# A change to a kernel

A Trainium2 kernel in raw Bass. Each change is traced through the code before it is run; then its result is given, and at the end why.

## The inputs

From the reference program:

~~~python
D_MODEL = 1024
BATCH = 1
SEQ = 2048
DEPTH = 1
CHUNK = 64
Q_BLOCK = 128
EPS = 1e-6
N_HEADS_A = 8
N_KV_A = 2
HEAD_DIM = 64
ROT_DIM = HEAD_DIM // 4
ROPE_THETA = 500000.0
N_IDX_HEADS = 8
IDX_DIM = 32
IDX_ROT_DIM = IDX_DIM // 4
TOPK_MAX = 256
WIDTH_A = N_HEADS_A * HEAD_DIM
POOL_WINDOWS = (2, 4, 8, 16)
N_POOL_GROUPS = 4
POOL_GROUP_DIM = 128
WIDTH_B = N_POOL_GROUPS * POOL_GROUP_DIM
N_BRANCHES = 2
SPLIT_SIZES = (
    WIDTH_A,
    N_KV_A * HEAD_DIM,
    N_KV_A * HEAD_DIM,
    N_IDX_HEADS * IDX_DIM,
    IDX_DIM,
    N_IDX_HEADS,
    WIDTH_A,
    WIDTH_B,
    WIDTH_B,
    N_BRANCHES * D_MODEL,
)
D_IN = int(sum(SPLIT_SIZES))
SPLIT_POINTS = [int(s) for s in np.cumsum(SPLIT_SIZES)[:-1]]
N_Q_HEADS = 8
N_KV_HEADS = 2
GQ = N_Q_HEADS // N_KV_HEADS
WINDOW = 128
BLOCK = 128
ROPE_THETA_2 = 10000.0
D_A = N_Q_HEADS * HEAD_DIM
D_KV = N_KV_HEADS * HEAD_DIM
CHUNK_2 = 128
N_GROUPS = 4
D_B = D_MODEL // 2
GROUP_W = D_B // N_GROUPS
NEG = -1e30
def setup_inputs(seed=0):
    out = dict(first_inputs(seed))
    for name, value in second_inputs(seed + 1).items():
        if name != "x":
            out[name + "_2"] = value
    return out
def setup_inputs(seed=0):
    import zlib
    import numpy as np
    out = dict(_drawn_inputs(seed))
    spreads = {}
    factors = {'norm_g': 5.422,
     'merge_bias': 8.0,
     'q_norm_g': 8.0,
     'k_norm_g': 8.0,
     'g_post_2': 33.744,
     'sinks_2': 200.0,
     'ln_v_g_2': 64.0,
     'ln_v_b_2': 200.0,
     'b_ada_2': 8.0,
     'g_pre_2': 8.0,
     'b_s_2': 33.89,
     'w_proj_a_2': 6.49}
    for name, (base, spread) in spreads.items():
        noise = np.random.default_rng([zlib.crc32(name.encode()), seed]).standard_normal(out[name].shape)
        drawn = base * np.exp(spread * noise) if base else spread * noise
        out[name] = __import__('jax').numpy.asarray(drawn.astype(out[name].dtype))
    for name, factor in factors.items():
        out[name] = (out[name] * factor).astype(out[name].dtype)
    return out
~~~

## The kernel

This version passes the check below. Parts that the changes do not touch are left out, as marked.

~~~python
from contextlib import ExitStack
import numpy as np
import concourse.bass as bass
from concourse import mybir
ALU = mybir.AluOpType
ACT = mybir.ActivationFunctionType
F32 = mybir.dt.float32
F32R = mybir.dt.float32r
BF16 = mybir.dt.bfloat16
F16 = mybir.dt.float16
I32 = mybir.dt.int32
U32 = mybir.dt.uint32
AX = mybir.AxisListType.X
DS = bass.ds
P = 128
SEQ = 2048
D = 1024
T = SEQ // P
KD = D // P
BANK = 512
# ... lines 21 to 36 left out
Q2, K2, V2, ZA2, UB2, VB2, ZB2, GA2 = 0, 512, 640, 768, 1280, 1792, 2304, 2816
# ... lines 38 to 43 left out
    for theta, half in FREQS:
        out.append(np.float32(theta) ** (-np.arange(half, dtype=np.float32) / np.float32(half)))
    return [float(v) for v in np.concatenate(out)]
class Counter:
    def __init__(self, eng, sem, base=0):
        self.eng, self.sem, self.base, self.n = eng, sem, base, 0
    def __call__(self, ins):
        ins.then_inc(self.sem, 1)
        self.n += 1
        self.eng.wait_ge(self.sem, self.base + self.n)
def f32(ap):
    return ap.bitcast(F32)
# ... lines 56 to 62 left out
def constants(c, sb, sem):
# ... lines 64 to 91 left out
    def rows_waited(eng):
        eng.wait_ge(rows_loaded, 16 * 7)
# ... lines 94 to 117 left out
    def angles(dve):
# ... lines 119 to 137 left out
        nc.vector.sem_inc(ang_ready, 1)
# ... lines 139 to 156 left out
def modulation(c, sb, ps, sem):
# ... lines 158 to 167 left out
    col = ps("col", [P, BANK])
    gate = ps("gate", [P, 2, BANK])
    c_loaded, w_loaded, w_free = sem("c_loaded"), [sem("wada_even"), sem("wada_odd")], sem("wada_free")
# ... lines 171 to 178 left out
    def load_chunk(sp, n):
        if n >= 2:
            sp.wait_ge(w_free, n - 1)
        sp.dma_start(wada[:, n % 2, :, :], c.w_ada_2[0, :, n * BANK:(n + 1) * BANK].rearrange("(k p) n -> p k n", p=P)
                     ).then_inc(w_loaded[n % 2], 16)
# ... lines 184 to 189 left out
    def product(pe, n):
        if n == 0:
            pe.wait_ge(c_ready, 1)
        pe.wait_ge(w_loaded[n % 2], 16 * (n // 2 + 1))
        if n < 4:
            for j in range(4):
                for k in range(KD):
                    last = nc.tensor.matmul(col[:, 4 * n + j:4 * n + j + 1], wada[:, n % 2, k, j * P:(j + 1) * P],
# ... lines 198 to 203 left out
    def combine(dve):
        step = Counter(dve, ada_chain)
        dve.wait_ge(w_free, CHUNKS_ADA)
        step(nc.vector.tensor_tensor(bada[:], bada[:], col[:, 0:2 * KD], ALU.add))
        nc.vector.tensor_copy(c.ada_b[:], bada[:, 0:KD])
        nc.vector.scalar_tensor_tensor(out=c.ada_a[:], in0=bada[:, KD:2 * KD], scalar=1.0, in1=gpre[:], op0=ALU.add, op1=ALU.mult)
# ... lines 210 to 216 stand in the diff
        for offset, stage in stages:
            t = u - offset
            if 0 <= t < T:
                stage(t, t % 2, t // 2)
    for u in range(first):
        step(u)
        if u == 1 and weights:
            weights()
        if u == 2 and later:
            later()
    if eng is not None:
        with eng.Fori(0, turns) as i:
            for u in (first, first + 1):
                for offset, stage in stages:
                    t = u - offset
                    stage(i * 2 + t, t % 2, i + t // 2)
    else:
        for u in range(first, first + 2 * turns):
# ... lines 235 to 240 stand in the diff
    sb, ps, sem = c.alloc(stack, "t2" if second else "t1")
    x_dram = c.x1 if second else c.x
    w_dram = c.w_in_2 if second else c.w_in
    hT_dram = c.hT
# ... lines 245 to 248 left out
        half = HD // 2
    else:
        pieces = [(0, 0, 3 * THIRD)]
        banks = [(b * THIRD, b * BANK, THIRD) for b in range(3)]
# ... lines 253 to 258 stand in the diff
    w_lo = sb("w_lo", [P, KD, width], F32R)
    x_in = sb("x_in", [P, 2, D], F32)
    xs = sb("xs", [P, 2, D], F32)
# ... lines 262 to 265 left out
    hT = sb("hT_slot", [P, 2, 2, KD, P], F32R)
# ... lines 267 to 296 left out
    w_loaded = [sem(f"w_loaded{k}") for k in range(KD)]
    w_hi_done, w_lo_done = sem("w_hi"), sem("w_lo")
    setup, setup_dve, setup_pe = sem("setup"), sem("setup_dve"), sem("setup_pe")
    x_loaded = [sem("x_even"), sem("x_odd")]
    h_stored, out_stored = [sem("hs_even"), sem("hs_odd")], [sem("os_even"), sem("os_odd")]
    v_stored = [sem("vs_even"), sem("vs_odd")]
    names = ["ss_done", "ms_done", "rms_done", "xs_done", "xT_done", "h_done", "hi_done", "lo_done", "proj_done", "pj_done",
             "msh_done", "qn_done", "pack_hi", "lo_dve", "lo_pool", "turned_a", "turned_b", "out_act_a", "out_dve_a",
             "out_dve_b"]
    names += ["mean_done", "var_done", "vr_done", "vn_done", "vnhi_done"] if second else \
        ["sq_done", "ssh_done", "rh_done", "out_act_b"]
    s = {n: sem(n) for n in names}
# ... lines 309 to 314 stand in the diff
        eng.wait_ge(s[name], t + 1 + SEED - depth)
    def cos(t, lo, n, heads):
        return spread(c.cos[:].rearrange("p t f -> p (t f)")[:, DS(t * NF + lo, n)], 1, heads)
    def sin(t, lo, n, heads):
        return spread(c.sin[:].rearrange("p t f -> p (t f)")[:, DS(t * NF + lo, n)], 1, heads)
    def rotate(step, x, tmp, t, lo, n, heads):
        a, b = x[:, :, 0:n], x[:, :, n:2 * n]
        cs, sn = cos(t, lo, n, heads), sin(t, lo, n, heads)
# ... lines 323 to 326 left out
        nc.vector.tensor_tensor(a, tmp[:, 0], tmp[:, 1], ALU.subtract)
# ... lines 328 to 332 left out
    with nc.Block() as block:
        @block.sync
        def _(sp):
# ... lines 336 to 350 left out
            for k in range(KD):
                for src, dst, n in pieces:
                    sp.dma_start(w_raw[:, k, dst:dst + n],
                                 w_dram[0, k * P:(k + 1) * P, src:src + n]).then_inc(w_loaded[k], 16)
# ... lines 355 to 363 left out
            def store_h(t, slot, used):
                sp.wait_ge(s["lo_done"], t + 1 + SEED)
                sp.dma_start(hT_dram[:, :, :, DS(t * P, P)].rearrange("j k p t -> p j k t"),
                             f32(hT[:, slot])).then_inc(h_stored[slot], 16)
            def store_v(t, slot, used):
# ... lines 369 to 376 left out
            def store_turned(t, slot, used):
# ... lines 378 to 388 left out
                else:
                    sp.dma_start(c.kiT[:, DS(row, P)], f32(kiT[:, slot])).then_inc(out_stored[slot], 16)
# ... lines 391 to 398 stand in the diff
                sp.wait_ge(h_stored[slot], 16 * T // 2)
                sp.wait_ge(v_stored[slot], 16 * T // 2)
                sp.wait_ge(out_stored[slot], 16 * STORES * T // 2)
        @block.gpsimd
        def _(pool):
            for name in names:
                nc.gpsimd.sem_inc(s[name], SEED)
# ... lines 406 to 445 left out
            def pack_low(t, slot, used):
# ... lines 447 to 450 left out
                for g in range(NKV):
                    last = nc.gpsimd.tensor_tensor(k_pack[:, g, 1], spread(qn[:, slot, NH + g, :], 1, 2), f32(k_pack[:, g, 0]),
                                                   ALU.subtract)
                last.then_inc(s["lo_pool"], 1)
            if second:
                pipeline(pool, [(SCALE, inverse_norm), (H, h_low), (PACK, pack_low), (HEADS, head_norms)], setup_masks)
            else:
                pipeline(pool, [(SCALE, inverse_norm), (HEADS, head_norms), (H, h_low), (PACK, pack_low)], setup_masks)
        @block.scalar
        def _(act):
            def split_weights():
                for k in range(KD):
                    act.wait_ge(w_loaded[k], 16 * len(pieces))
                    nc.scalar.activation(w_hi[:, k, :], w_raw[:, k, :], ACT.Copy).then_inc(w_hi_done, 1)
            def setup_high():
                if second:
                    act.wait_ge(setup_pe, 1)
# ... lines 468 to 473 stand in the diff
                reuse(act, "xT_done", t, 2)
                nc.scalar.activation(xs[:, slot, :], x_in[:, slot, :], ACT.Square, scale=D ** -0.5, accum_out=ss[:, slot:slot + 1]
                                     ).then_inc(s["ss_done"], 1)
            def h_high(t, slot, used):
                done(act, "h_done", t)
                reuse(act, "proj_done", t, 2)
                if not (isinstance(used, int) and used == 0):
                    act.wait_ge(h_stored[slot], used * 16)
                nc.scalar.activation(hT[:, slot, 0], h32[:], ACT.Copy).then_inc(s["hi_done"], 1)
            def projected(t, slot, used):
                done(act, "proj_done", t)
# ... lines 485 to 495 left out
            def head_squares(t, slot, used):
# ... lines 497 to 507 left out
            def pack_high(t, slot, used):
# ... lines 509 to 520 left out
                if not second:
                    qi = pj[:, slot, QI1:KI1].rearrange("p (h w) -> p h w", h=IH)
                    nc.scalar.activation(qi_pack[:, :, :, 0, :], spread(qi, 2, 2), ACT.Copy)
                    last = nc.scalar.activation(ki_pack[:, 0], spread(pj[:, slot, KI1:WI1], 1, 2), ACT.Copy)
                last.then_inc(s["pack_hi"], 1)
            def spatial_high(t, slot, used):
                done(act, "vn_done", t)
                reuse(act, "turned_b", t, 1)
                nc.scalar.activation(vn[:, 0], gv[:], ACT.Copy).then_inc(s["vnhi_done"], 1)
            def turned_q(t, slot, used):
                done(act, "turned_a", t)
                if not (isinstance(used, int) and used == 0):
                    act.wait_ge(out_stored[slot], used * 16 * STORES)
                nc.scalar.activation(qT[:, slot], pk_ps[:, 0:NH, :], ACT.Copy).then_inc(s["out_act_a"], 1)
            def turned_qi(t, slot, used):
                done(act, "turned_b", t)
# ... lines 537 to 543 stand in the diff
        @block.vector
        def _(dve):
            if not second:
                frequencies(dve)
            def split_weights():
                for k in range(KD):
                    dve.wait_ge(w_hi_done, k + 1)
                    nc.vector.tensor_tensor(w_lo[:, k, :], w_raw[:, k, :], f32(w_hi[:, k, :]),
                                            ALU.subtract).then_inc(w_lo_done, 1)
            def setup_low():
                if second:
                    dve.wait_ge(setup_pe, 2)
                    nc.vector.tensor_tensor(wsT[:, 1], pk_ps[:, 0:4, :], f32(wsT[:, 0]), ALU.subtract).then_inc(setup_pe, 1)
# ... lines 557 to 562 stand in the diff
                reuse(dve, "xT_done", t, 2)
                nc.vector.tensor_scalar(xs[:, slot, :], x_in[:, slot, :], rms[:, slot:slot + 1], None, ALU.mult
                                        ).then_inc(s["xs_done"], 1)
            def h(t, slot, used):
                step = Counter(dve, chain_h, t * N_H)
                done(dve, "xT_done", t)
                reuse(dve, "lo_done", t, 1)
                if second:
                    step(nc.vector.tensor_tensor(h32[:], xT_ps[:], spread(c.ada_a[:], 2, P), ALU.mult))
                    nc.vector.tensor_tensor(h32[:], h32[:], spread(c.ada_b[:], 2, P), ALU.add
                                            ).then_inc(s["h_done"], 1)
                else:
                    if isinstance(t, int) and t == 0:
                        wait_gcol(dve)
                    nc.vector.tensor_tensor(h32[:], xT_ps[:], spread(c.gcol[:], 2, P), ALU.mult
                                            ).then_inc(s["h_done"], 1)
# ... lines 579 to 582 left out
            def heads(t, slot, used):
# ... lines 584 to 604 left out
                else:
# ... lines 606 to 617 left out
                    nc.vector.sem_inc(s["qn_done"], 1)
# ... lines 619 to 626 left out
            def pack_low(t, slot, used):
# ... lines 628 to 630 left out
                if second:
                    nc.vector.tensor_tensor(q_pack[:, :, 1, :], qs[:, 0:NH, :], f32(q_pack[:, :, 0, :]), ALU.subtract)
                    done(dve, "vnhi_done", t)
                    nc.vector.tensor_tensor(vn[:, 1], gv[:], f32(vn[:, 0]), ALU.subtract).then_inc(s["lo_dve"], 1)
                else:
                    nc.vector.tensor_tensor(q_pack[:, :, 1, :], qs[:, 0:NH, :], f32(q_pack[:, :, 0, :]), ALU.subtract)
                    qi3 = pj[:, slot, QI1:KI1].rearrange("p (h w) -> p h w", h=IH)
                    nc.vector.tensor_tensor(qi_pack[:, :, :, 1, :], spread(qi3, 2, 2), f32(qi_pack[:, :, :, 0, :]),
                                            ALU.subtract)
                    nc.vector.tensor_tensor(ki_pack[:, 1], spread(pj[:, slot, KI1:WI1], 1, 2), f32(ki_pack[:, 0]),
                                            ALU.subtract).then_inc(s["lo_dve"], 1)
            def turned_k(t, slot, used):
                done(dve, "turned_a", t)
# ... lines 644 to 646 left out
            def turned_rest(t, slot, used):
                done(dve, "turned_b", t)
                if second:
                    nc.vector.tensor_tensor(svT[:, slot], pk_ps[:, 0:4, :], bs_row[:], ALU.add
                                            ).then_inc(s["out_dve_b"], 1)
                else:
# ... lines 653 to 659 stand in the diff
        @block.tensor
        def _(pe):
            def turn_spatial():
# ... lines 663 to 666 left out
            def turn_x(t, slot, used):
                if not second and isinstance(t, int) and t == 0:
                    wait_ident(pe)
                done(pe, "xs_done", t)
                reuse(pe, "h_done", t, 1)
# ... lines 672 to 674 left out
            def products(t, slot, some):
                for w0, p0, n in some:
                    for k in range(KD):
                        if isinstance(t, int) and t == 0 and w0 == 0:
                            pe.wait_ge(w_lo_done, k + 1)
                        hi, lo = hT[:, slot, 0, k, :], hT[:, slot, 1, k, :]
                        o, wh, wl = pj_ps[:, p0:p0 + n], w_hi[:, k, w0:w0 + n], w_lo[:, k, w0:w0 + n]
                        nc.tensor.matmul(o, hi, wh, start=(k == 0), stop=False)
                        nc.tensor.matmul(o, hi, wl, start=False, stop=False)
                        last = nc.tensor.matmul(o, lo, wh, start=False, stop=(k == KD - 1))
                return last
            def project_first(t, slot, used):
# ... lines 687 to 689 left out
            def project_rest(t, slot, used):
                products(t, slot, banks[1:]).then_inc(s["proj_done"], 1)
                if second and isinstance(t, int) and t == 0:
                    turn_spatial()
            def turn_heads(t, slot, used):
# ... lines 695 to 708 left out
            def turn_rest(t, slot, used):
                done(pe, "out_act_a", t)
                done(pe, "out_dve_a", t)
                if second:
                    for g in range(4):
                        hi, lo = vn[:, 0, g * P:(g + 1) * P], vn[:, 1, g * P:(g + 1) * P]
                        nc.tensor.matmul(pk_ps[:, g, :], hi, wsT[:, 0, g, :], start=True, stop=False)
                        nc.tensor.matmul(pk_ps[:, g, :], hi, wsT[:, 1, g, :], start=False, stop=False)
                        last = nc.tensor.matmul(pk_ps[:, g, :], lo, wsT[:, 0, g, :], start=False, stop=True)
                else:
                    for h in range(IH):
# ... lines 720 to 726 stand in the diff
GATES = 2 * D // P
CHUNKS = STRAIGHT + GATES
BATCHES = [((15, 11, 5), (13, 9, 7, 3)), ((14, 10, 4), (12, 8, 6, 2))]
NB = 7
NACT = 3
KEYS = 1024
def phase_first(c, stack):
    nc = c.nc
    sb, ps, sem = c.alloc(stack, "p1")
    w_dram = c.w_in
    KINDS = [("z", k) for k in (0, 1, 2, 3, 8, 9, 10, 11)] + [("u", k) for k in range(4, 8)] + [("g", k) for k in range(GATES)]
    LEAD = 3
    PLACES = [(p, 0) for p in range(LEAD)] + [(p, 1) for p in range(LEAD)] + \
        [(p, g) for p in range(LEAD, CHUNKS - LEAD) for g in range(UNITS)] + \
# ... lines 741 to 743 left out
    SLOTS_W, NPR, NO = 3, 4, 4
    TRIES = 32
    TRY_OF = [30 - j for j in range(31)]
    def unit_of(n):
        half, at = divmod(n, N_HALF)
        place, g = PLACES[at]
# ... lines 750 to 753 left out
    def last_unit(m):
        return (m // CHUNKS) * N_HALF + max(a for a, (p, _) in enumerate(PLACES) if p == m % CHUNKS)
# ... lines 756 to 761 left out
    HEADS = [[(b, i, k0, min(KEYS, (i + 1) * P - k0), h) for b, i in enumerate(tiles) for k0 in range(0, (i + 1) * P, KEYS)
              for h in range(IH)] for tiles in TILES]
    N_HEADS = len(HEADS[0])
    IDX_UNITS = [(0, 15), (52, 72)]
    TRY_UNITS = [(15, 52), (72, 106)]
# ... lines 767 to 772 left out
    def slices(half, x):
        lo, hi = IDX_UNITS[half]
        return max(0, (hi - lo) * KD * (x + 1 - FROM[half]) // (N_HEADS - FROM[half]))
    def beside_head(half, x, lag):
        lo, hi = IDX_UNITS[half]
        return [n for n in range(lo, hi) if slices(half, x - lag - 1) < (n - lo + 1) * KD <= slices(half, x - lag)]
    def beside_try(half, j):
        lo, hi = TRY_UNITS[half]
# ... lines 781 to 786 left out
    hT = sb("hT", [P, 2, KD, HALF], F32R)
    w_raw = sb("w_raw", [P, 2, KD, P], F32)
    w_hi = sb("w_hi", [P, SLOTS_W, KD, P], F32R)
    w_lo = sb("w_lo", [P, SLOTS_W, KD, P], F32R)
# ... lines 791 to 811 left out
    pr = [ps(f"pr{n}", [P, BANK]) for n in range(NPR)]
    sc_ps = [ps(f"sc_ps{n}", [P, KEYS]) for n in range(2)]
    h_loaded = [[sem(f"h_loaded{g}{k}") for k in range(KD)] for g in range(UNITS)]
    w_loaded = [sem("w_even"), sem("w_odd")]
    w_hi_done, w_lo_done = sem("w_hi_done"), [sem(f"w_lo_done{n}") for n in range(SLOTS_W)]
    unit_done, evac_done, mul_done = sem("unit_done"), sem("evac_done"), sem("mul_done")
# ... lines 818 to 823 left out
    def wait_freed(eng, n):
        if unit_of(n)[3] == "z":
            eng.wait_ge(mul_done, zs(n + 1))
        else:
            eng.wait_ge(evac_done, n + 1)
    def wait_split(eng, m):
        eng.wait_ge(w_lo_done[m % SLOTS_W], m // SLOTS_W + 1)
    with nc.Block() as block:
        @block.sync
        def _(sp):
            def load_w(m):
                if m >= 2:
                    wait_split(sp, m - 2)
                kind, k = KINDS[m % CHUNKS]
                col = (GA1 if kind == "g" else ZA1) + k * P
                sp.dma_start(w_raw[:, m % 2], w_dram[0, :, col:col + P].rearrange("(k p) n -> p k n", p=P)
                             ).then_inc(w_loaded[m % 2], 16)
            def load_h(half, g):
                if half:
                    sp.wait_ge(unit_done, half * N_HALF - (0 if g else LEAD))
                t0 = half * HALF + g * BANK
                for k in range(KD):
                    sp.dma_start(f32(hT[:, :, k, g * BANK:(g + 1) * BANK]),
                                 c.hT[:, k, :, t0:t0 + BANK].rearrange("j p t -> p j t")).then_inc(h_loaded[g][k], 16)
# ... lines 848 to 914 left out
        def _(pool):
# ... lines 916 to 918 left out
            for m in range(2 * CHUNKS):
                if not in_index(m):
                    pool.wait_ge(w_hi_done, m + 1)
# ... lines 922 to 927 left out
                    last.then_inc(w_lo_done[m % SLOTS_W], 1)
        @block.scalar
        def _(act):
            def split(m):
                act.wait_ge(w_loaded[m % 2], 16 * (m // 2 + 1))
                if m >= SLOTS_W:
                    act.wait_ge(unit_done, last_unit(m - SLOTS_W) + 1)
                nc.scalar.activation(w_hi[:, m % SLOTS_W], w_raw[:, m % 2], ACT.Copy).then_inc(w_hi_done, 1)
            def unit(n):
# ... lines 937 to 939 left out
                act.wait_ge(unit_done, n + 1)
                if n >= NO:
                    act.wait_ge(stored[n % NO], 16 * (n // NO))
                if kind == "u":
                    nc.scalar.activation(o_sb[:, n % NO], pr[n % NPR][:], ACT.Copy).then_inc(evac_done, 1)
                elif kind == "z":
                    nc.scalar.activation(o_sb[:, n % NO], pr[n % NPR][:], ACT.Sigmoid).then_inc(evac_done, 1)
# ... lines 947 to 996 left out
        def _(dve):
            def low_part(m):
                dve.wait_ge(w_hi_done, m + 1)
                nc.vector.tensor_tensor(w_lo[:, m % SLOTS_W], w_raw[:, m % 2], f32(w_hi[:, m % SLOTS_W]), ALU.subtract
                                        ).then_inc(w_lo_done[m % SLOTS_W], 1)
            def unit(n):
# ... lines 1003 to 1005 left out
                if unit_of(n)[3] == "z":
                    dve.wait_ge(evac_done, n + 1)
                    nc.vector.tensor_tensor(o_sb[:, n % NO], pr[n % NPR][:], o_sb[:, n % NO], ALU.mult).then_inc(mul_done, 1)
# ... lines 1009 to 1028 left out
            def begin(half, step):
# ... lines 1030 to 1033 left out
                nc.vector.sem_inc(cand_ready, 1)
# ... lines 1035 to 1108 left out
        def _(pe):
            def products(n, k):
                half, place, g, _, _ = unit_of(n)
                m = half * CHUNKS + place
                if k == 0:
                    if n == first_unit(m):
                        wait_split(pe, m)
                    if n >= NPR:
                        wait_freed(pe, n - NPR)
                if place == 0:
                    pe.wait_ge(h_loaded[g][k], 16 * (half + 1))
                hi, lo = hT[:, 0, k, g * BANK:(g + 1) * BANK], hT[:, 1, k, g * BANK:(g + 1) * BANK]
                wh, wl = w_hi[:, m % SLOTS_W, k, :], w_lo[:, m % SLOTS_W, k, :]
                nc.tensor.matmul(pr[n % NPR][:], wh, hi, start=(k == 0), stop=False)
                nc.tensor.matmul(pr[n % NPR][:], wh, lo, start=False, stop=False)
                last = nc.tensor.matmul(pr[n % NPR][:], wl, hi, start=False, stop=(k == KD - 1))
                if k == KD - 1:
                    last.then_inc(unit_done, 1)
# ... lines 1127 to 1151 left out
def phase_attention(c, stack):
    nc = c.nc
    sb, ps, sem = c.alloc(stack, "a1")
# ... lines 1155 to 1157 left out
    BATCHED = 8
# ... lines 1159 to 1177 left out
    scored, read, maxed, negated, exped = sem("scored"), sem("read"), sem("maxed"), sem("negated"), sem("exped")
# ... lines 1179 to 1182 left out
    TURNS = [(i, g) for i in range(T) for g in range(NKV)]
# ... lines 1184 to 1187 left out
    KEYS = [sum(i + 1 for i, _ in TURNS[:turn]) for turn in range(N_TURNS + 1)]
# ... lines 1189 to 1194 left out
    def packed():
        out, b, col = [], 0, 0
        for i, _ in TURNS:
            n = (i + 1) * P
            if col + n > SEQ:
                b, col = b + 1, 0
# ... lines 1201 to 1203 left out
    BINS = packed()
# ... lines 1205 to 1208 left out
    def place(turn, r):
        b, col = BINS[turn]
# ... lines 1211 to 1213 left out
    def feeding():
# ... lines 1215 to 1217 left out
        done = 0
        for turn, (i, _) in enumerate(TURNS):
# ... lines 1220 to 1222 left out
            for x, (r, m) in enumerate(items):
# ... lines 1224 to 1227 left out
                done = step
# ... lines 1229 to 1243 left out
    with nc.Block() as block:
# ... lines 1245 to 1299 left out
        def _(dve):
# ... lines 1301 to 1327 left out
            def invert(turn, r):
# ... lines 1329 to 1334 left out
                lo = st - r if turn < BATCHED else st
# ... lines 1336 to 1376 left out
        def _(pe):
# ... lines 1378 to 1391 left out
            def turn_keys(n):
# ... lines 1393 to 1397 left out
                for r in range(REP):
                    at, col = place(turn, r)
# ... lines 1400 to 1420 left out
def phase_pool(c, stack):
    nc = c.nc
    sb, ps, sem = c.alloc(stack, "pl")
    G = len(WINDOWS)
# ... lines 1425 to 1430 left out
    w_raw = sb("w_raw", [P, G, P], F32)
    w_hi = sb("w_hi", [P, G, P], F32R)
    w_lo = sb("w_lo", [P, G, P], F32R)
# ... lines 1434 to 1436 left out
    u_loaded, z_loaded, w_loaded = [sem("u_even"), sem("u_odd")], [sem("z_even"), sem("z_odd")], sem("w_loaded")
    halo, w_hi_done, w_lo_done = sem("halo"), sem("w_hi_done"), sem("w_lo_done")
# ... lines 1439 to 1441 left out
    with nc.Block() as block:
# ... lines 1443 to 1481 left out
        def _(dve):
            step = Counter(dve, chain)
            def pool_group(g):
# ... lines 1485 to 1487 left out
                while span < w:
                    lo = 2 * span - 1
# ... lines 1490 to 1516 left out
        def _(pe):
            pe.wait_ge(w_lo_done, 1)
# ... lines 1519 to 1532 left out
def phase_output(c, stack, second):
    nc = c.nc
    sb, ps, sem = c.alloc(stack, "o2" if second else "o1")
# ... lines 1536 to 1542 left out
    NO = 4
    tag = "r2" if second else "r1"
    yT = sb("yT", [P, T, KD, P], F32)
    w_hi = sb("w_hi", [P, KD, D], F32R)
    with ExitStack() as shared:
        w_raw = c.alloc(shared, tag)[0]("w_raw", [P, KD, D], F32)
    w_lo = sb("w_lo", [P, KD, D], F32R)
# ... lines 1550 to 1562 left out
    w_loaded, w_hi_done, w_lo_done = [sem(f"w_loaded{n}") for n in range(KD)], sem("w_hi_done"), sem("w_lo_done")
# ... lines 1564 to 1578 left out
    def wait_low(eng, x):
        if x in ON_DVE:
            eng.wait_ge(lo_done[0], ON_DVE.index(x) + 1)
        else:
            eng.wait_ge(lo_done[1], x + 1 - sum(y in ON_DVE for y in range(x)))
# ... lines 1584 to 1587 left out
    with nc.Block() as block:
        @block.sync
        def _(sp):
# ... lines 1591 to 1597 left out
            def load_weights(n):
                for half, w in enumerate((wa, wb)):
                    sp.dma_start(part(w_raw, n)[:, half * KB:(half + 1) * KB],
                                 w[0, :, n * P:(n + 1) * P].rearrange("(k p) n -> p k n", p=P)).then_inc(w_loaded[n], 16)
# ... lines 1602 to 1638 left out
            sp.wait_ge(out_done, T)
            sp.dma_start(out_dram[(T - 1) * P:, :], x_out[:, (T - 1) % 2]).then_inc(stored[(T - 1) % 2], 16)
            for s in (0, 1):
                sp.wait_ge(stored[s], 16 * T // 2)
        @block.gpsimd
        def _(pool):
            def low(t):
                pool.wait_ge(y_hi_done, t + 1)
                nc.gpsimd.tensor_tensor(y_lo[:, t % 2], tile(t), f32(y_hi[:, t % 2]), ALU.subtract).then_inc(y_lo_done, 1)
# ... lines 1648 to 1668 left out
        def _(act):
            def high(t):
# ... lines 1671 to 1675 left out
                nc.scalar.activation(y_hi[:, t % 2], tile(t), ACT.Copy).then_inc(y_hi_done, 1)
            def high_weights(n):
                act.wait_ge(w_loaded[n], 32)
                nc.scalar.activation(part(w_hi, n), part(w_raw, n), ACT.Copy).then_inc(w_hi_done, 1)
            high_weights(0)
            for x in range(GROUPS * KD):
# ... lines 1682 to 1692 left out
                nc.scalar.activation(in_hi[:, x % RING], raw(x), ACT.Copy).then_inc(hi_done, 1)
            high(0)
            high(1)
            for k in range(KD):
                act.wait_ge(wo_loaded[k], 16)
                nc.scalar.activation(part(w_hi, k), part(w_raw, k), ACT.Copy).then_inc(wo_hi_done, 1)
# ... lines 1699 to 1710 left out
        def _(dve):
# ... lines 1712 to 1715 left out
            def low_merge(n):
                dve.wait_ge(w_hi_done, n + 1)
                nc.vector.tensor_tensor(part(w_lo, n), part(w_raw, n), f32(part(w_hi, n)), ALU.subtract).then_inc(w_lo_done, 1)
            low_merge(0)
            for x in ON_DVE:
                dve.wait_ge(hi_done, x + 1)
                nc.vector.tensor_tensor(in_lo[:, x], raw(x), f32(in_hi[:, x]), ALU.subtract).then_inc(lo_done[0], 1)
# ... lines 1723 to 1753 left out
        def _(pe):
            def branch(u, half):
                tg, dc = divmod(u, KD)
                cols = slice(dc * P, (dc + 1) * P)
                if half == 0:
                    if tg == 0:
                        pe.wait_ge(w_lo_done, dc + 1)
# ... lines 1761 to 1797 left out
def phase_second(c, stack):
    nc = c.nc
    sb, ps, sem = c.alloc(stack, "p2")
    w_dram = c.w_in_2
    KINDS = [("z", k) for k in range(4)] + [x for k in range(4) for x in (("u", k), ("b", k))] + \
        [("g", k) for k in range(GATES)]
    COLUMN = {"z": ZA2, "u": UB2, "b": ZB2, "g": GA2}
    LEAD = 3
    PLACES = [(p, 0) for p in range(LEAD)] + [(p, 1) for p in range(LEAD)] + \
        [(p, g) for p in range(LEAD, CHUNKS - LEAD) for g in range(UNITS)] + \
        [(p, 0) for p in range(CHUNKS - LEAD, CHUNKS)] + [(p, 1) for p in range(CHUNKS - LEAD, CHUNKS)]
    N_HALF = len(PLACES)
    N_UNITS = 2 * N_HALF
    SLOTS_W, NPR, NO = 3, 3, 4
    def unit_of(n):
        half, at = divmod(n, N_HALF)
        place, g = PLACES[at]
        kind, k = KINDS[place]
        return half, place, g, kind, k
    def first_unit(m):
        return (m // CHUNKS) * N_HALF + min(a for a, (p, _) in enumerate(PLACES) if p == m % CHUNKS)
    def last_unit(m):
# ... lines 1820 to 1827 stand in the diff
    N = len(TURNS)
    HALF_TURNS = N // 2
    SCALE = HD ** -0.5
# ... lines 1831 to 1834 left out
        return sum(len(key_tiles(i)) for i, _ in TURNS[:turn])
    def turn_at(n, first):
        half, at = divmod(n, N_HALF)
# ... lines 1838 to 1847 stand in the diff
    qT = sb("qT", [P, 2, NH, P], F32R)
    kT = sb("kT", [P, 2, 2 * NKV, WIN], F32R)
    v = sb("v", [P, 2, 2, 2, NKV, P], F32R)
# ... lines 1851 to 1856 left out
    total = sb("total", [P, 2, REP], F32)
    inv = sb("inv", [P, 2, REP], F32)
    pt = sb("pt", [P, NT, 2, REP * P], F32R)
    z = sb("z", [P, 2, PAIRS, P], F32)
    aT = sb("aT", [P, 2, PAIRS, P], F32)
    pr = [ps(f"pr{n}", [P, BANK]) for n in range(NPR)]
    s_ps = ps("s_ps", [P, REP, WIN])
    t_ps = [ps(f"t_ps{n}", [P, REP, P]) for n in range(2)]
    o_ps = ps("o_ps", [P, REP * P])
    h_loaded = [[sem(f"h_loaded{g}{k}") for k in range(KD)] for g in range(UNITS)]
    w_loaded = [sem("w_even"), sem("w_odd")]
    w_hi_done, w_lo_done = sem("w_hi_done"), sem("w_lo_done")
    unit_done, evac_done, mul_done, b_done, u_done = (sem("unit_done"), sem("evac_done"), sem("mul_done"), sem("b_done"),
# ... lines 1870 to 1874 left out
    scored, read, peaked, negated, exped = sem("scored"), sem("read"), sem("peaked"), sem("negated"), sem("exped")
    summed, inv_done, normed = sem("summed"), sem("inv_done"), sem("normed")
    turned, hi_done, lo_done, weighed, gated = sem("turned"), sem("hi_done"), sem("lo_done"), sem("weighed"), sem("gated")
    def wait_freed(eng, n):
        if unit_of(n)[3] in "zb":
            eng.wait_ge(mul_done, count(n + 1, "zb"))
        else:
            eng.wait_ge(evac_done, n + 1)
    def out_slot(n):
        return count(n, "zbg") % NO, count(n, "zbg") // NO
    with nc.Block() as block:
        @block.sync
        def _(sp):
            def load_w(m):
                if m >= 2:
                    sp.wait_ge(w_lo_done, m - 1)
                kind, k = KINDS[m % CHUNKS]
                col = COLUMN[kind] + k * P
                sp.dma_start(w_raw[:, m % 2], w_dram[0, :, col:col + P].rearrange("(k p) n -> p k n", p=P)
                             ).then_inc(w_loaded[m % 2], 16)
            def load_h(half, g):
                if half:
# ... lines 1897 to 1903 stand in the diff
                if i >= 2:
                    sp.wait_ge(weighed, keys_before(2 * (i - 1)))
                sp.dma_start(f32(qT[:, s]).rearrange("p h t -> p (h t)"), c.qT[i]).then_inc(tile_loaded[s], 16)
                sp.dma_start(f32(kT[:, s, :, lo * P:]), c.kT[:, :, (i - 1 + lo) * P:(i + 1) * P].rearrange("j p t -> p j t")
                             ).then_inc(tile_loaded[s], 16)
                sp.dma_start(f32(v[:, s, lo:]).rearrange("p t j g w -> p t (j g w)"),
                             c.v[i - 1 + lo:i + 1].rearrange("t p n -> p t n")).then_inc(tile_loaded[s], 16)
# ... lines 1911 to 1943 left out
            def store_a(turn):
                i, g = TURNS[turn]
# ... lines 1946 to 1957 stand in the diff
                for m in split_at(n):
                    if 4 <= m + 2 < 2 * CHUNKS:
                        load_w(m + 2)
# ... lines 1961 to 1964 left out
                if n == N_HALF - LEAD:
                    load_h(1, 0)
                if n == N_HALF:
                    load_h(1, 1)
# ... lines 1969 to 1972 left out
                if turn is not None and turn % 2 == 0 and 2 <= turn // 2 + 1 < T:
# ... lines 1974 to 1983 left out
                sp.wait_ge(stored[slot], 16 * len([n for n in range(N_UNITS) if unit_of(n)[3] != "u" and out_slot(n)[0] == slot]))
            for s in (0, 1):
# ... lines 1986 to 1991 stand in the diff
                                        ).then_inc(w_lo_done, 1)
            def normalise(turn):
                s, lo = turn % 2, 0 if TURNS[turn][0] else P
                pool.wait_ge(inv_done, turn + 1)
                nc.gpsimd.tensor_tensor(prob[:, s, :, lo:], prob[:, s, :, lo:], spread(inv[:, s], 2, WIN - lo), ALU.mult
                                        ).then_inc(normed, 1)
            for n in range(N_UNITS):
                for m in split_at(n):
                    split(m)
                turn = turn_at(n, SCORES_AT)
                if turn is not None:
# ... lines 2003 to 2008 stand in the diff
                    act.wait_ge(unit_done, last_unit(m - SLOTS_W) + 1)
                nc.scalar.activation(w_hi[:, m % SLOTS_W], w_raw[:, m % 2], ACT.Copy).then_inc(w_hi_done, 1)
            def unit(n):
                _, _, g, kind, _ = unit_of(n)
                act.wait_ge(unit_done, n + 1)
                if kind == "u":
                    if count(n, "u") >= UNITS:
                        act.wait_ge(b_done, count(n, "u") - 1)
                    nc.scalar.activation(ug[:, g], pr[n % NPR][:], ACT.Gelu).then_inc(evac_done, 1)
                else:
# ... lines 2019 to 2021 left out
                    nc.scalar.activation(o_sb[:, slot], pr[n % NPR][:], ACT.Sigmoid).then_inc(evac_done, 1)
            def exponentials(turn):
                s, lo = turn % 2, 0 if TURNS[turn][0] else P
# ... lines 2025 to 2048 left out
        def _(dve):
            def scores(turn):
                i, g = TURNS[turn]
                s, lo = turn % 2, 0 if i else P
# ... lines 2053 to 2073 left out
            def low_parts(turn):
                for j in range(len(key_tiles(TURNS[turn][0]))):
                    n = keys_before(turn) + j
                    dve.wait_ge(hi_done, n + 1)
                    nc.vector.tensor_tensor(pt[:, n % NT, 1], t_ps[n % 2][:].rearrange("p h t -> p (h t)"), f32(pt[:, n % NT, 0]),
                                            ALU.subtract).then_inc(lo_done, 1)
# ... lines 2080 to 2088 left out
            def unit(n):
# ... lines 2090 to 2095 left out
                elif kind in "zb":
                    slot, _ = out_slot(n)
                    dve.wait_ge(evac_done, n + 1)
                    nc.vector.tensor_tensor(o_sb[:, slot], pr[n % NPR][:], o_sb[:, slot], ALU.mult).then_inc(mul_done, 1)
# ... lines 2100 to 2103 left out
            for n in range(N_UNITS):
# ... lines 2105 to 2111 left out
                turn = turn_at(n, WEIGH_AT)
                if turn is not None:
                    finish(turn)
# ... lines 2115 to 2120 stand in the diff
                if n == first_unit(m):
                    pe.wait_ge(w_lo_done, m + 1)
# ... lines 2123 to 2131 stand in the diff
                    last = nc.tensor.matmul(pr[n % NPR][:], wl, hi, start=False, stop=(k == KD - 1))
                last.then_inc(unit_done, 1)
            def scores(turn):
                i, g = TURNS[turn]
                s, lo = i % 2, 0 if i else P
# ... lines 2137 to 2140 left out
                for r in range(REP):
                    for part in (0, 1):
                        last = nc.tensor.matmul(s_ps[:, r, lo:], qT[:, s, g * REP + r, :], kT[:, s, 2 * g + part, lo:],
                                                start=(part == 0), stop=(part == 1))
                last.then_inc(scored, 1)
            def turn_keys(turn):
                i, g = TURNS[turn]
                pe.wait_ge(normed, turn + 1)
                for j, kt in enumerate(key_tiles(i)):
# ... lines 2150 to 2152 left out
                    for r in range(REP):
                        col = (kt - i + 1) * P
# ... lines 2155 to 2169 left out
            for n in range(N_UNITS):
# ... lines 2171 to 2173 left out
                turn = turn_at(n, WEIGH_AT)
                if turn is not None:
                    weigh(turn)
# ... lines 2177 to 2183 stand in the diff
    c.nc, c.out = nc, out
    (c.x, c.positions, c.norm_g, c.w_in, c.merge_bias, c.q_norm_g, c.k_norm_g, c.pool_w, c.pool_scale,
     c.w_branch_a, c.w_branch_b, c.w_out, c.c_2, c.positions_2, c.w_ada_2, c.b_ada_2, c.g_pre_2, c.g_post_2,
     c.w_in_2, c.sinks_2, c.ln_v_g_2, c.ln_v_b_2, c.w_s_2, c.b_s_2, c.w_proj_a_2, c.w_proj_b_2, c.w_out_2) = ins
    def alloc(stack, prefix):
        def sb(name, shape, dt):
            return stack.enter_context(nc.sbuf_tensor(f"{prefix}_{name}", shape, dt))
        def ps(name, shape):
            return stack.enter_context(nc.psum_tensor(f"{prefix}_{name}", shape, F32))
        def sem(name):
            return nc.alloc_semaphore(f"{prefix}_{name}")
        return sb, ps, sem
    c.alloc = alloc
# ... lines 2197 to 2199 left out
    c.hT = dram("s_hT", [2, KD, P, SEQ])
# ... lines 2201 to 2215 left out
        sb, _, _ = alloc(keep, "keep")
# ... lines 2217 to 2263 left out
~~~

## The check

Each version is built for the chip and then run in the instruction-level simulator with its race detector on. The run must end, and the outputs must be finite and agree with the reference within bounds. A version can fail by a data race, a semaphore race, a deadlock, NaN or inf, wrong values, a read of memory that it has not written, or a refusal by the build. The simulator fills memory that was never written with NaN and refuses most reads of bytes that still belong to an earlier tile. The race detector takes semaphore waits and drains, with what follows from them, as order. Queue order serves between TensorE's matmuls and transposes, except in the row-tile case below; on another engine it does not order a compute instruction's write after an earlier compute instruction's read, whatever the distance. It also counts as data races, when nothing orders them, two engines on one PSUM bank and 32-partition quadrant, reads included; two matmuls from different row tiles of one tiling mode into one bank and quadrant; and two Pool instructions in which different Q7 cores both read or both write the same 16 partitions, the cores being counted from each operand's start partition. A wait on an engine's compute instruction covers its earlier compute instructions. Most reads of SBUF or PSUM bytes last written under another tensor's name are refused, padding included.

## Change 1, to the kernel above

~~~diff
--- before.py
+++ after.py
@@ -210,7 +210,14 @@
         step(nc.vector.tensor_tensor(gate_b[:], gate[:].rearrange("p a b -> p (a b)"), gate_b[:], ALU.add))
         step(nc.vector.tensor_tensor(c.gpost_gate[:], g_post[:], gate_b[:], ALU.mult))
     return CHUNKS_ADA, load_rows, load_chunk, sigmoid, silu, product, combine
-def pipeline(eng, stages, weights=None, later=None):
+def handed_on(c, stack, name):
+    sb, _, _ = c.alloc(stack, name)
+    w_raw = sb("w_raw", [P, 2, KD, P], F32)
+    w_hi = sb("w_hi", [P, 3, KD, P], F32R)
+    w_lo = sb("w_lo", [P, 3, KD, P], F32R)
+    hT = [sb(f"hT{g}", [P, 2, KD, BANK], F32R) for g in range(2)]
+    return w_raw, w_hi, w_lo, hT
+def pipeline(eng, stages, weights=None, later=None, ending=None):
     first = max(offset for offset, _ in stages)
     turns = (T - first) // 2
     def step(u):
@@ -235,6 +242,8 @@
             step(u)
     for u in range(first + 2 * turns, T + first):
         step(u)
+        if ending:
+            ending(u - T)
 def phase_tokens(c, stack, second):
     SCALE, H, PROJECT, HEADS, PACK, TURN = range(6)
     nc = c.nc
@@ -253,6 +262,10 @@
         width = 3 * THIRD
         half = HD // 8
     QK = NH + NKV
+    if second:
+        with ExitStack() as shared:
+            next_raw, next_hi, next_lo, next_hT = handed_on(c, shared, "t2n")
+            c.heads = [c.alloc(shared, "t2n")[1](f"pr{n}", [P, BANK]) for n in range(2)]
     w_hi = sb("w_hi", [P, KD, width], F32R)
     with ExitStack() as shared:
         w_raw = c.alloc(shared, "t2r" if second else "t1r")[0]("w_raw", [P, KD, width], F32)
@@ -309,6 +322,8 @@
     chain_h, chain_n, chain_v = sem("chain_h"), sem("chain_n"), sem("chain_v")
     SEED = 2
     STORES = 3 if second else 4
+    next_loaded, next_h_loaded = [sem(f"next_loaded{m}") for m in range(3)], [[sem(f"next_h{g}{k}") for k in range(KD)] for g in range(2)]
+    next_hi_done, next_lo_done, next_done = sem("next_hi_done"), sem("next_lo_done"), sem("next_done")
     def done(eng, name, t):
         eng.wait_ge(s[name], t + 1 + SEED)
     def reuse(eng, name, t, depth):
@@ -391,8 +406,32 @@
                     sp.wait_ge(s["out_act_b"], now)
                     sp.dma_start(c.qiT[DS(tile, 1)].rearrange("o p n -> (o p) n"),
                                  f32(qiT[:, slot]).rearrange("p h t -> p (h t)")).then_inc(out_stored[slot], 16)
+            def load_next(m):
+                if m == 2:
+                    sp.wait_ge(next_lo_done, 1)
+                col = ZA2 + m * P
+                sp.dma_start(next_raw[:, m % 2], w_dram[0, :, col:col + P].rearrange("(k p) n -> p k n", p=P)
+                             ).then_inc(next_loaded[m], 16)
+            def load_next_h(g):
+                for k in range(KD):
+                    sp.dma_start(f32(next_hT[g][:, :, k]), hT_dram[:, k, :, g * BANK:(g + 1) * BANK].rearrange("j p t -> p j t")
+                                 ).then_inc(next_h_loaded[g][k], 16)
+            def ahead(turn):
+                if turn == H + 1:
+                    done(sp, "proj_done", T - 1)
+                    for slot in (0, 1):
+                        sp.wait_ge(h_stored[slot], 16 * T // 2)
+                    load_next(0)
+                    load_next(1)
+                    load_next_h(0)
+                    load_next(2)
+                    load_next_h(1)
             pipeline(None, [(SCALE - 1, next_x), (TURN, store_turned), (H, store_h),
-                            (PACK, store_v)])
+                            (PACK, store_v)], ending=ahead if second else None)
+            if second:
+                for g in range(2):
+                    for k in range(KD):
+                        sp.wait_ge(next_h_loaded[g][k], 16)
             if not second:
                 rows_waited(sp)
             for slot in (0, 1):
@@ -468,6 +507,10 @@
                     nc.scalar.activation(wsT[:, 0], pk_ps[:, 0:4, :], ACT.Copy).then_inc(setup_pe, 1)
                 else:
                     sines(act)
+            def next_high(turn):
+                for m in {PROJECT: (0, 1), TURN - 1: (2,)}.get(turn, ()):
+                    act.wait_ge(next_loaded[m], 16)
+                    nc.scalar.activation(next_hi[:, m], next_raw[:, m % 2], ACT.Copy).then_inc(next_hi_done, 1)
             def squares(t, slot, used):
                 act.wait_ge(x_loaded[slot], used * 16 + 16)
                 reuse(act, "ms_done", t, 2)
@@ -537,7 +580,7 @@
                 nc.scalar.activation(qiT[:, slot], pk_ps[:, 0:IH, :], ACT.Copy).then_inc(s["out_act_b"], 1)
             if second:
                 pipeline(act, [(TURN, turned_q), (SCALE, squares), (H, h_high), (PACK, spatial_high), (PACK, pack_high),
-                               (HEADS, head_squares), (PROJECT, projected)], split_weights, setup_high)
+                               (HEADS, head_squares), (PROJECT, projected)], split_weights, setup_high, next_high)
             else:
                 pipeline(act, [(TURN, turned_q), (HEADS, head_squares), (SCALE, squares), (H, h_high), (TURN, turned_qi),
                                (PACK, pack_high), (PROJECT, projected)], split_weights, setup_high)
@@ -557,6 +600,11 @@
                 else:
                     angles(dve)
                     rows(dve)
+            def next_low(turn):
+                for m in {PROJECT: (0, 1), TURN - 1: (2,)}.get(turn, ()):
+                    dve.wait_ge(next_hi_done, m + 1)
+                    nc.vector.tensor_tensor(next_lo[:, m], next_raw[:, m % 2], f32(next_hi[:, m]), ALU.subtract
+                                            ).then_inc(next_lo_done, 1)
             N_H, N_N, N_V = (1, 3, 1) if second else (0, 6, 0)
             def scaled(t, slot, used):
                 done(dve, "rms_done", t)
@@ -653,7 +701,7 @@
                     nc.vector.tensor_copy(kiT[:, slot], pk_ps[:, IH, :]).then_inc(s["out_dve_b"], 1)
             if second:
                 pipeline(dve, [(TURN, turned_k), (PACK, spatial), (H, h), (SCALE, scaled), (TURN, turned_rest), (PACK, pack_low),
-                               (HEADS, heads)], split_weights, setup_low)
+                               (HEADS, heads)], split_weights, setup_low, next_low)
             else:
                 pipeline(dve, [(TURN, turned_k), (HEADS, sums), (H, h), (SCALE, scaled), (HEADS, heads), (TURN, turned_rest),
                                (PACK, pack_low)], split_weights, setup_low)
@@ -720,7 +768,22 @@
                         nc.tensor.transpose(pk_ps[:, h, :], f32(qi_pack[:, h]).rearrange("p d j w -> p (d j w)"), c.ident[:])
                     last = nc.tensor.transpose(pk_ps[:, IH, :], f32(ki_pack[:]).rearrange("p j d w -> p (j d w)"), c.ident[:])
                 last.then_inc(s["turned_b"], 1)
-            pipeline(pe, [(TURN, turn_heads), (H, turn_x), (PROJECT, project_first), (TURN, turn_rest), (PROJECT, project_rest)])
+            def next_unit(turn):
+                m = turn - (TURN - 2)
+                if m not in (0, 1):
+                    return
+                pe.wait_ge(next_lo_done, m + 1)
+                done(pe, "h_done", T - 1)
+                for k in range(KD):
+                    if m == 0:
+                        pe.wait_ge(next_h_loaded[0][k], 16)
+                    hi, lo = next_hT[0][:, 0, k], next_hT[0][:, 1, k]
+                    nc.tensor.matmul(c.heads[m][:], next_hi[:, m, k], hi, start=(k == 0), stop=False)
+                    nc.tensor.matmul(c.heads[m][:], next_hi[:, m, k], lo, start=False, stop=False)
+                    last = nc.tensor.matmul(c.heads[m][:], next_lo[:, m, k], hi, start=False, stop=(k == KD - 1))
+                last.then_inc(next_done, 1)
+            pipeline(pe, [(TURN, turn_heads), (H, turn_x), (PROJECT, project_first), (TURN, turn_rest), (PROJECT, project_rest)],
+                     ending=next_unit if second else None)
 HALF = SEQ // 2
 UNITS = HALF // BANK
 STRAIGHT = 12
@@ -1820,8 +1883,9 @@
         return (m // CHUNKS) * N_HALF + max(a for a, (p, _) in enumerate(PLACES) if p == m % CHUNKS)
     def count(n, kinds):
         return sum(unit_of(u)[3] in kinds for u in range(n))
+    READY = 2
     def split_at(n):
-        return [m for m in range(2 * CHUNKS) if n == (0 if m < SLOTS_W else last_unit(m - SLOTS_W) + 1)]
+        return [m for m in range(SLOTS_W, 2 * CHUNKS) if n == last_unit(m - SLOTS_W) + 1]
     PAIRS = REP // 2
     WIN = 2 * P
     TURNS = [(i, g) for i in range(T) for g in range(NKV)]
@@ -1838,10 +1902,7 @@
         r, rest = divmod(at - first, 3)
         return half * HALF_TURNS + r if rest == 0 and 0 <= r < HALF_TURNS else None
     SCORES_AT, KEYS_AT, WEIGH_AT = 6, 9, 10
-    hT = sb("hT", [P, 2, KD, HALF], F32R)
-    w_raw = sb("w_raw", [P, 2, KD, P], F32)
-    w_hi = sb("w_hi", [P, SLOTS_W, KD, P], F32R)
-    w_lo = sb("w_lo", [P, SLOTS_W, KD, P], F32R)
+    w_raw, w_hi, w_lo, hT = handed_on(c, stack, "p2n")
     o_sb = sb("o_sb", [P, NO, BANK], F32)
     ug = sb("ug", [P, UNITS, BANK], F32)
     sv = sb("sv", [P, 2, BANK], F32)
@@ -1897,7 +1958,7 @@
                     sp.wait_ge(unit_done, half * N_HALF - (0 if g else LEAD))
                 t0 = half * HALF + g * BANK
                 for k in range(KD):
-                    sp.dma_start(f32(hT[:, :, k, g * BANK:(g + 1) * BANK]),
+                    sp.dma_start(f32(hT[g][:, :, k]),
                                  c.hT[:, k, :, t0:t0 + BANK].rearrange("j p t -> p j t")).then_inc(h_loaded[g][k], 16)
             def load_tile(i):
                 s, lo = i % 2, 0 if i else 1
@@ -1946,12 +2007,7 @@
                 sp.wait_ge(gated, 2 * (turn + 1))
                 sp.dma_start(c.aT[2 * g:2 * g + 2, :, i * P:(i + 1) * P].rearrange("c p t -> p c t"), aT[:, turn % 2]
                              ).then_inc(a_stored[turn % 2], 16)
-            load_w(0)
-            load_w(1)
-            load_h(0, 0)
-            load_w(2)
             load_tile(0)
-            load_h(0, 1)
             load_w(3)
             load_tile(1)
             for n in range(N_UNITS):
@@ -1986,6 +2042,9 @@
                 sp.wait_ge(a_stored[s], 16 * T)
         @block.gpsimd
         def _(pool):
+            nc.gpsimd.sem_inc(w_lo_done, SLOTS_W)
+            nc.gpsimd.sem_inc(w_loaded[0], 32)
+            nc.gpsimd.sem_inc(w_loaded[1], 16)
             def split(m):
                 pool.wait_ge(w_hi_done, m + 1)
                 nc.gpsimd.tensor_tensor(w_lo[:, m % SLOTS_W], w_raw[:, m % 2], f32(w_hi[:, m % SLOTS_W]), ALU.subtract
@@ -2003,6 +2062,7 @@
                     normalise(turn)
         @block.scalar
         def _(act):
+            nc.scalar.sem_inc(w_hi_done, SLOTS_W)
             def split(m):
                 act.wait_ge(w_loaded[m % 2], 16 * (m // 2 + 1))
                 if m >= SLOTS_W:
@@ -2115,6 +2175,7 @@
                 unit(n)
         @block.tensor
         def _(pe):
+            nc.tensor.sem_inc(unit_done, READY)
             def products(n):
                 half, place, g, _, _ = unit_of(n)
                 m = half * CHUNKS + place
@@ -2123,9 +2184,9 @@
                 if n >= NPR:
                     wait_freed(pe, n - NPR)
                 for k in range(KD):
-                    if place == 0:
-                        pe.wait_ge(h_loaded[g][k], 16 * (half + 1))
-                    hi, lo = hT[:, 0, k, g * BANK:(g + 1) * BANK], hT[:, 1, k, g * BANK:(g + 1) * BANK]
+                    if place == 0 and half:
+                        pe.wait_ge(h_loaded[g][k], 16)
+                    hi, lo = hT[g][:, 0, k], hT[g][:, 1, k]
                     wh, wl = w_hi[:, m % SLOTS_W, k, :], w_lo[:, m % SLOTS_W, k, :]
                     nc.tensor.matmul(pr[n % NPR][:], wh, hi, start=(k == 0), stop=False)
                     nc.tensor.matmul(pr[n % NPR][:], wh, lo, start=False, stop=False)
@@ -2177,7 +2238,8 @@
                 turn = turn_at(n, SCORES_AT)
                 if turn is not None:
                     scores(turn)
-                products(n)
+                if n >= READY:
+                    products(n)
 PHASES = ["tok1", "proj1", "att1", "pool", "out1", "tok2", "second", "out2"]
 def build_program(nc, ins, out):
     c = Ctx()
~~~

### Trace

1. The hunks, in order:
- `handed_on` allocates `w_raw`, `w_hi`, `w_lo` and two `hT{g}` under a given prefix; `pipeline` gains `ending(u - T)`.
- phase_tokens, second pass: allocates that set as `t2n`, plus PSUM `t2n_pr0/1`, in a stack closed before `w_hi`; adds semaphores `next_*`.
- sync: `load_next`, `load_next_h`, `ahead`, final waits on `next_h_loaded`.
- scalar `next_high`, vector `next_low`, tensor `next_unit`: they run at the drain turns.
- phase_second: `READY = 2`; `split_at` starts at 3; buffers come from `handed_on(c, stack, "p2n")`; `hT[g]` indexing; the first loads are removed; seeds on `w_lo_done`, `w_loaded`, `w_hi_done`, `unit_done`; the half-0 wait on `h_loaded` is dropped; products for n < 2 are skipped.

2. Do the ending turns line up? T = 16. The stage lists shown reach TURN = 5, so `first` = 5, `turns` = 5, and the last loop runs u = 15 to 20. `ending` gets -1 to 4. `ahead` fires at 2 (u = 18), `next_high` and `next_low` at 2 for m = 0, 1 and at 4 for m = 2, `next_unit` at 3 and 4 for m = 0, 1. All fire once.

3. Can those turns lock? sync at u = 18 waits for `proj_done` of t = 15, made by the tensor engine at u = 17, and for the `h_stored` totals, whose last store is issued at u = 16. It issues loads 0, 1 and h group 0, then waits `next_lo_done` >= 1. scalar and vector reach their turn 2 after their u = 18 stages, which need sync only up to its own u = 18 stores, already issued. Load 2 is then released and reaches `next_high` at turn 4. PE at turn 3 waits `next_lo_done` 1 and at turn 4 waits 2. No cycle is seen in these lines.

4. Do the handed-on bytes collide with live buffers in tok2? The set takes 8 + 12 + 12 + 32 + 32 KiB = 96 KiB. Width is 768, so `w_hi` and `w_lo` take 24 KiB each, with `w_raw` sharing `w_lo`'s place. Relative to the start, `next_raw` is 0-8, `next_hi` 8-20, `next_lo` 20-32: all over `w_hi` and `w_lo`, last read by products, which `proj_done` of t = 15 closes. `hT0` at 32-64 covers the rest of `w_lo`, then `x_in` and `xs`; their uses precede `xT_done` in the chain to `proj_done`. `hT1` at 64-96 covers `hT_slot` and buffers on left-out lines 262-265 and 267-296. `load_next_h(1)` comes behind sync's waits for `proj_done`, `h_stored` and `next_lo_done`; which buffers lie there cannot be settled from the printed lines.

5. Is `load_next(2)` safe on `next_raw` slot 0? It needs `next_lo_done` 1, and `next_low` for m = 0 itself waited for `next_hi_done` 1, so both readers of slot 0 are finished. Closed. Slot 2 of `next_hi` is fresh, also closed.

6. PSUM: `t2n_pr0/1` take two banks in the first places of this phase. `next_unit` waits for `h_done` of T - 1, which fits `xT_ps` (1024 fp32 per partition, two banks) lying there; the allocation order is left out. If so, vector's last read is over. The operands are F32R with one bank per product, in the form of the existing products: legal.

7. Do the seeds in phase_second match the counts? `split_at` now begins at m = 3. `load_w(3)` waits `w_lo_done` >= 2, met by the seed of 3. scalar at m = 3 waits `w_loaded[1]` >= 32: seed 16 plus one DMA of 16. At m = 4 it waits `w_loaded[0]` >= 48: 32 + 16. Pool waits `w_hi_done` >= 4: 3 + 1. PE's first product is n = 2; `unit_done` seeded at 2 then becomes 3, so scalar's `unit(2)` passes at 3. In half 1, `h_loaded` is 16, one load per buffer. For n = 3 (place 0, g = 1, half 0) no wait is left, but tok2's sync ended on waits for every `next_h_loaded`. The counts hold.

8. Who writes the bytes phase_second reads first, and under what name? `alloc` forms `f"{prefix}_{name}"`. tok2 fills `t2n_w_hi`, `t2n_w_lo`, `t2n_hT0`, `t2n_hT1`. phase_second calls `handed_on(c, stack, "p2n")`, so it holds `p2n_w_hi`, `p2n_w_lo`, `p2n_hT0`, `p2n_hT1`: new tensors. The diff removes `load_w(0..2)` and `load_h(0, 0/1)` and skips splits 0 to 2, so nothing writes the `p2n` names before first use. PE at n = 2 has place 2, m = 2 and reads `w_hi[:, 2, 0, :]` and `hT[0][:, 0, 0]`. Even if the addresses coincide, those bytes were last written as `t2n_*`. The check refuses most reads of bytes last written under another tensor's name.

9. The same for PSUM. The `pr` line in phase_second is unchanged, giving `p2_pr0` and `p2_pr1`. With n = 0 and 1 skipped, their products stand under `t2n_pr0/1`. `unit(0)` on scalar passes `unit_done` >= 1 from the seed and runs `pr[n % NPR][:]` with `ACT.Sigmoid`: a read of `p2_pr0` that nobody wrote by that name. `c.heads` is not read in the printed lines of phase_second. The Trainium skill's PSUM page says data persists physically, so a chip might hand the values over; the simulator's ownership rule does not.

10. Could a rewrite under the new name come first? `load_w(3)` writes only `p2n_w_raw` slot 1, and the split of m = 3 waits for `last_unit(0) + 1` units; n = 2 comes before that. Nothing closes step 8.

11. Ranking: the cross-name reads at the start of phase_second are met on every schedule, by PE at n = 2 and by scalar at unit 0. The possible race of `hT1` against hidden tok2 buffers is only a possibility. Order and counts elsewhere hold. The forecast is a refused read of bytes that still belong to the `t2n` tensors.

Verdict before the run: it reads memory that it has not written, or goes out of bounds (chance of passing: 10 in 100).

### Result

The version read memory that it had not written, or went out of bounds.

~~~text
RuntimeError: Attempt to read data for sbuf tensor p2n_w_hi (id: 157) accessed memory that's potentially conflicting with
  - t2n_w_hi (line 2252, 
~~~

## Trying a fix

Steps 8 and 9 already found this fault. The reader is `p2n_w_hi` (id 157); the earlier owner is `t2n_w_hi`, and the message is cut inside its `(line 2252,`. The repair must access the `t2n` tensors while the second phase reserves their places; `hT` and `pr0/1` need the same.

~~~diff
--- before.py
+++ after.py
@@ -265,5 +265,5 @@
     if second:
         with ExitStack() as shared:
-            next_raw, next_hi, next_lo, next_hT = handed_on(c, shared, "t2n")
+            c.handed = next_raw, next_hi, next_lo, next_hT = handed_on(c, shared, "t2n")
             c.heads = [c.alloc(shared, "t2n")[1](f"pr{n}", [P, BANK]) for n in range(2)]
     w_hi = sb("w_hi", [P, KD, width], F32R)
@@ -1903,5 +1903,6 @@
         return half * HALF_TURNS + r if rest == 0 and 0 <= r < HALF_TURNS else None
     SCORES_AT, KEYS_AT, WEIGH_AT = 6, 9, 10
-    w_raw, w_hi, w_lo, hT = handed_on(c, stack, "p2n")
+    handed_on(c, stack, "p2n")
+    w_raw, w_hi, w_lo, hT = c.handed
     o_sb = sb("o_sb", [P, NO, BANK], F32)
     ug = sb("ug", [P, UNITS, BANK], F32)
@@ -1921,5 +1922,5 @@
     z = sb("z", [P, 2, PAIRS, P], F32)
     aT = sb("aT", [P, 2, PAIRS, P], F32)
-    pr = [ps(f"pr{n}", [P, BANK]) for n in range(NPR)]
+    pr = c.heads + [ps(f"pr{n}", [P, BANK]) for n in range(NPR)][len(c.heads):]
     s_ps = ps("s_ps", [P, REP, WIN])
     t_ps = [ps(f"t_ps{n}", [P, REP, P]) for n in range(2)]
~~~

Writes and reads of the handed-on data now use one set of names, and the `p2n` and `p2_pr0/1` allocations still hold the space, so totals do not change. This rests on both phases starting at the same SBUF and PSUM address, which the overlap in the message makes likely. The main risk is `hT1` over unprinted buffers of the token phase, and the last unawaited products rely on the end of the block. Seeds and counts hold. Chance of passing: 72 in 100.

The patched version deadlocked.

~~~text
DeadlockException: Deadlock detected!
simulate(): machine quiescent with 29 timeline(s) still parked — deadlock:
  core 0 I-20604: parked on SemWait { wait: SyncWait { sync_type: semaphore, id: 119, ant_name: Some("p2_w_lo_done"), wait_mode: sem_ge_imm, wait_value: Some(5), wait_reg: None }, receive_overhead_ns: 0 }
  core 0 I-21197: parked on SemWait { wait: SyncWait { sync_type: semaphore, id: 118, ant_name: Some("p2_w_hi_done"), wait_mode: sem_ge_imm, wait_value: Some(5), wait_reg: None }, receive_overhead_ns: 35 }
  core 0 I-21199: parked on DeviceAcquire { device: Engine { engine: Pool, component: WAIT_STAGE }, role: OTHER, parts: DeviceParts { mask: 65535, mode: 0 } }
  core 0 I-21201: parked on DeviceAcquire { device: Engine { engine: Pool, component: WAIT_STAGE }, role: OTHER, parts: DeviceParts { mask: 65535, mode: 0 } }
[cut]
~~~

### A second try, on top of the first

The first fault is gone: no ownership refusal is reported, and a lost load that it hid now shows. The message, cut after four entries, has I-20604 waiting for `p2_w_lo_done` 5 and I-21197 for `p2_w_hi_done` 5. Both need chunk m = 4. Scalar's `split(4)` waits `w_loaded[0]` >= 48; the seed gives 32, so `load_w(4)` must add 16. In the original, `split_at(0)` held m = 2, whose loop body issued `load_w(m + 2)`, that is `load_w(4)`. The changed `split_at` starts at `SLOTS_W` = 3, so the loop issues `load_w(5)` first. The prologue issues only `load_w(3)`, and `load_w(6)` then waits for 5. Step 7 counted a load that nobody issues. The repair must restore it; the prologue does so without repeating splits 0 to 2.

~~~diff
--- before.py
+++ after.py
@@ -2012,4 +2012,5 @@
             load_w(3)
             load_tile(1)
+            load_w(4)
             for n in range(N_UNITS):
                 for m in split_at(n):
~~~

`load_w(4)` waits `w_lo_done` >= 3, which the seed meets, and writes raw slot 0, whose readers ended in the token phase. `w_loaded[0]` then reaches 48, `split(4)` runs, and loads 5 and 6 follow in order. Every chunk from 3 on is loaded once. What remains is the chance that `hT1` lay under live token buffers, or that an unprinted line relied on splits 0 to 2. Chance of passing: 77 in 100.

The patched version passed the check.

The pass confirms that `load_w(4)` was the missing load and that the handed-on handles carry the right values; it was not run on a chip. The deadlock is cured with the original load order, and no hand-over is given up. "Seeds and counts hold" in the first try is false: `w_loaded[0]` lacked 16. No run tested the `pr` hunk alone, and `next_done` is still awaited on no printed line.

## Why change 1 failed

The rule that decides the refusal comes from the check: most reads of bytes last written under another tensor's name are refused. Reading `c.handed` satisfies it without moving data, while the `p2n` call only reserves the space. The shapes and order of `handed_on` are the same, so on a chip the bytes would likely have been the right ones: that refusal is the checker's. Not run on a chip.

The deadlock has another rule: a semaphore wait ends only if every increment that it counts is issued. Each split's loop body with `4 <= m + 2 < 2 * CHUNKS` also issues the load two chunks on, so dropping such a split from the loop drops that load. This fault lies in the program's own order of work, not in a naming rule.

The earlier kernel loaded and split chunks 0 to 2 in phase_second under its own names, and those splits also issued the load of chunk 4.

The trace in hindsight. The forecast was right, by the real cause: step 8 decided it. Step 7 is false at "`w_loaded[0]` >= 48: 32 + 16", and so are "The counts hold" and step 11's "Order and counts elsewhere hold"; the first try's run showed the hang that stood behind the refusal.

Step 4's "Width is 768" is not printed for the second pass and is probably false: tok2 makes `svT` from `gv`, and `COLUMN` in phase_second has no `VB2`, so tok2 likely projects those 512 columns as well, 1280 in all, which shifts the byte ranges of that step. Steps 4 and 6 rested on left-out allocations; the pass of the patched version, whose tok2 loads are unchanged, settles both for the simulator.

Step 9's PSUM fault is absent from the patched version, which takes `c.heads`; no run shows it.

To carry over. When one phase hands buffers to the next, check that the reader uses the writer's own tensor handles, since most reads through a tensor re-allocated at the same place under a new prefix are refused until the bytes have been written under the new name. When a loop's first trips are removed, also look for loads that those trips issued for later chunks.
